# A change to a kernel

A Trainium2 kernel in raw Bass. Each change is traced through the code before it is run; then its result is given, and at the end why.

## The inputs

From the reference program:

~~~python
D_MODEL = 1024
BATCH = 1
SEQ = 512
DEPTH = 2
GRID_W = 64
CTX_LEN = 256
N_MIXERS = 2
N_HEADS = 16
HEAD_DIM = D_MODEL // N_HEADS
WIN_ROWS = 8
WIN_COLS = 16
CONV_WIDTH = 3
MLP_MULT = 4
D_FF = MLP_MULT * D_MODEL
N_CONV_LAYERS = (DEPTH + 1) // 2
N_ATTN_LAYERS = DEPTH // 2
RMS_EPS = 1e-6
NEG_INF = -1e30
ATTN_SCALE = HEAD_DIM ** -0.5
kernel_name = "hybrid_conv_natten_dit_block"
_drawn_inputs = setup_inputs
def setup_inputs(seed: int = 0) -> dict:
    key = jax.random.key(seed)
    ks = jax.random.split(key, 17)
    D = D_MODEL
    def nrm(k, shape, s):
        return jax.random.normal(k, shape, jnp.float32) * s
    return {
        "x": nrm(ks[0], (BATCH, SEQ, D), 1.0),
        "c": nrm(ks[1], (BATCH, D), 1.0),
        "ctx": nrm(ks[2], (BATCH, CTX_LEN, D), 1.0),
        "c_ctx": nrm(ks[3], (D,), 1.0),
        "norm1_g": 1.0 + nrm(ks[4], (DEPTH, D), 0.02),
        "norm2_g": 1.0 + nrm(ks[5], (DEPTH, D), 0.02),
        "ada_w": nrm(ks[6], (DEPTH, D, 6 * D), D ** -0.5),
        "ada_b": nrm(ks[7], (DEPTH, 6 * D), 0.01),
        "conv_in_w": nrm(ks[8], (N_CONV_LAYERS, D, 3 * D), D ** -0.5),
        "conv_w": nrm(ks[9], (N_CONV_LAYERS, CONV_WIDTH, D), CONV_WIDTH ** -0.5),
        "conv_out_w": nrm(ks[10], (N_CONV_LAYERS, D, D), D ** -0.5),
        "attn_qkv_w": nrm(ks[11], (N_ATTN_LAYERS, D, 3 * D), D ** -0.5),
        "attn_rpb": nrm(ks[12], (N_ATTN_LAYERS, N_HEADS, 2 * WIN_ROWS - 1, 2 * WIN_COLS - 1), 0.1),
        "attn_out_w": nrm(ks[13], (N_ATTN_LAYERS, D, D), D ** -0.5),
        "mlp_w1": nrm(ks[14], (DEPTH, D, D_FF), D ** -0.5),
        "mlp_w2": nrm(ks[15], (DEPTH, D_FF, D), D_FF ** -0.5),
        "final_g": 1.0 + nrm(ks[16], (D,), 0.02),
    }
def setup_inputs(seed=0):
    import zlib
    import numpy as np
    out = dict(_drawn_inputs(seed))
    spreads = {}
    factors = {'norm2_g': 3.351, 'attn_rpb': 64.0, 'final_g': 23.506, 'ctx': 64.0, 'c_ctx': 8.0}
    for name, (base, spread) in spreads.items():
        noise = np.random.default_rng([zlib.crc32(name.encode()), seed]).standard_normal(out[name].shape)
        drawn = base * np.exp(spread * noise) if base else spread * noise
        out[name] = __import__('jax').numpy.asarray(drawn.astype(out[name].dtype))
    for name, factor in factors.items():
        out[name] = (out[name] * factor).astype(out[name].dtype)
    return out
~~~

## The kernel

This version passes the check below. Parts that the changes do not touch are left out, as marked.

~~~python
from contextlib import ExitStack
import numpy as np
import concourse.bass as bass
from concourse import mybir
F32 = mybir.dt.float32
F32R = mybir.dt.float32r
ALU = mybir.AluOpType
ACT = mybir.ActivationFunctionType
AX_X = mybir.AxisListType.X
P = 128
D = 1024
KT = D // P
LAT, CTX = 512, 256
TOK = LAT + CTX
ROWS, COLS = 8, 64
# ... lines 16 to 18 left out
CHUNKS = F // D
EPS = 1e-6
MASKED = -1e30
LOWEST = -3.0e38
ATTN_SCALE = DH ** -0.5
# ... lines 24 to 26 left out
U_ATTN = U_MLP[0] + 2 * KT * CHUNKS
U_ATTN_OUT = U_ATTN + 3 * KT
U_MLP[1] = U_ATTN_OUT + KT
UNITS = U_MLP[1] + 2 * KT * CHUNKS
PRO = KT
WIDTH = [24, 32, 32, 24]
KEYS = [[(0, 64), (128, 256)], [(128, 384)], [(256, 512)], [(384, 512), (64, 128)]]
KEY_TILES = [
    [(0, 0, 64, 0), (1, 0, 128, 64)],
    [(1, 0, 128, 0), (2, 0, 128, 128)],
    [(2, 0, 128, 0), (3, 0, 128, 128)],
    [(3, 0, 128, 0), (0, 64, 128, 64)],
# ... lines 39 to 45 stand in the diff
def constants():
    ident = np.eye(P, dtype=np.float32)
# ... lines 48 to 56 left out
NCONST = 2 * P + 96
def free(view, dims):
    return bass.AP(view.tensor, view.offset, [list(view.ap[0])] + dims)
def build(nc, x, c, ctx, c_ctx, norm1_g, norm2_g, ada_w, ada_b, conv_in_w, conv_w, conv_out_w,
          attn_qkv_w, attn_rpb, attn_out_w, mlp_w1, mlp_w2, final_g, consts, out):
    base = (nc.sbuf_base + 63) // 64 * 64
    def at(name, shape, dt, word):
        assert base + 4 * (word + int(np.prod(shape[1:]))) <= nc.sbuf_usable_end, name
        return nc.alloc_sbuf_tensor_at(name, shape, dt, offset=base + 4 * word)
    o_x = 0
    o_h = o_x + KT * TOK
    o_g = o_h + 2 * KT * TOK
    o_s = o_g + 2 * KT * TOK
    o_wr = o_s + 6400
    o_ar = o_wr + 2 * KT * P
    o_wh = o_ar + 2 * KT * P
    o_wl = o_wh + 4 * KT * P
    o_acc = o_wl + 4 * KT * P
# ... lines 75 to 81 stand in the diff
    PRA = at("param_rows_a", [80, P], F32, o_h + KT * TOK)
    PRB = at("param_rows_b", [96, P], F32, o_h + KT * TOK + P)
# ... lines 84 to 86 left out
    GH_ = at("g_hi", [P, KT, TOK], F32R, o_g)
    GL_ = at("g_lo", [P, KT, TOK], F32R, o_g + KT * TOK)
    ADAF = at("ada_first", [P, KT, 2 * D], F32, o_g)
    OH = at("o_hi", [P, KT, LAT], F32R, o_g)
    OL = at("o_lo", [P, KT, LAT], F32R, o_g + KT * LAT)
    QH = at("q_hi", [P, 2, LAT], F32R, o_g + 2 * KT * LAT)
    QL = at("q_lo", [P, 2, LAT], F32R, o_g + 2 * KT * LAT + 2 * LAT)
    PTH = at("pt_hi", [P, 4, 2 * P], F32R, o_g + 2 * KT * LAT + 4 * LAT)
# ... lines 95 to 102 stand in the diff
    GF = at("conv_g", [P, 2, TOK], F32, o_s + 6 * TOK + 32)
    RR = at("relu", [P, 2, TOK], F32, o_s)
    AA = at("relu2", [P, 2, TOK], F32, o_s + 2 * TOK)
    T1 = at("normed", [P, 2, TOK], F32, o_s)
    HF = at("modulated", [P, 2, TOK], F32, o_s + 2 * TOK)
    AROW = at("ada_first_rows", [2, 4, 512], F32, o_s + 2 * TOK)
    SQ = at("squares", [P, 2, TOK], F32, o_s + 4096)
# ... lines 110 to 112 left out
    WH = at("w_hi", [P, 4, KT, P], F32R, o_wh)
    WL = at("w_lo", [P, 4, KT, P], F32R, o_wl)
    AC = at("ada_acc", [P, 2, 2, 512], F32, o_acc)
    DI = at("inv_diag", [P, TOK // P, P], F32, o_acc)
    EE = at("probs", [P, 2, 2, 512], F32, o_acc)
# ... lines 118 to 122 left out
    MSKR = at("window_masks", [P, 3, 32], F32R, w)
    w += 96
    ONES = at("ones", [P, P], F32, w)
    w += P
    PT_ = at("params", [P, 176], F32, w)
    w += 176
    ADA = at("ada", [P, 2, 2, 48], F32, w)
    w += 192
    AM = at("scale_terms", [P, 4, 2, KT], F32, w)
# ... lines 132 to 145 stand in the diff
    with ExitStack() as es:
        PS = es.enter_context(nc.psum_tensor("ps", [P, 4, 1024], F32))
        PSB = PS[:, :, :].rearrange("p s (b n) -> p (s b) n", b=2)
        def sem(name):
            return es.enter_context(nc.semaphore(name))
        x_in = [sem(f"x_in{t}") for t in range(TOK // P)]
        pa_in, pb_in, const_in, rpb_in, scratch_in = map(sem, ("pa_in", "pb_in", "const_in", "rpb_in", "scratch_in"))
# ... lines 153 to 159 stand in the diff
        hi_done, lo_done, units_done, act_evac, dve_evac = map(sem, (
            "hi_done", "lo_done", "units_done", "act_evac", "dve_evac"))
        ada_used, ada_red, ada_step, ada_set, am_set = map(sem, (
            "ada_used", "ada_red", "ada_step", "ada_set", "am_set"))
        sq_done, ss_done, ms_done, rms_done, rec_done, diag_done, inv_done = map(sem, (
# ... lines 165 to 171 stand in the diff
        y_out, yt_mm, row_done = map(sem, ("y_out", "yt_mm", "row_done"))
        block = es.enter_context(nc.Block())
# ... lines 174 to 176 left out
        def evac_counts(phase, i, s):
# ... lines 178 to 182 left out
            a, d = {"mlp0": (2 + KT, PRO + 3 * KT), "mlp1": (2 + KT + CHUNKS * KT, PRO + (4 + CHUNKS) * KT),
                    "attn_out": (2 + KT + CHUNKS * KT, PRO + (3 + CHUNKS) * KT)}[phase]
# ... lines 185 to 190 stand in the diff
        ADA_CONV = [[] for _ in range(12)]
        for b_, first in enumerate((0, 2, 5, 8)):
# ... lines 193 to 199 left out
        def _(sp):
# ... lines 201 to 210 left out
            def load(phase, i, s, src):
                u = unit_index(phase, i, s)
                sp.wait_ge(lo_done, u + 1)
                sp.dma_start(WR[:, s % 2, :, :], src).then_inc(w_in[s % 2], 16)
# ... lines 215 to 223 left out
            def mlp(layer, phase):
                w1 = mlp_w1[layer].rearrange("(k p) n -> p k n", p=P)
                w2 = mlp_w2[layer].rearrange("(k p) n -> p k n", p=P)
                with sp.Fori(0, CHUNKS) as i:
                    for s in range(KT):
                        load(phase, i, s, w1[:, :, bass.ds(i * D + s * P, P)])
                    for s in range(KT):
# ... lines 231 to 244 stand in the diff
            mlp(1, "mlp1")
            for k in range(KT):
                sp.wait_ge(row_done, k + 1)
                sp.dma_start(out[0].rearrange("(t p) n -> p t n", p=P)[:, :, k * P:(k + 1) * P],
                             OUTB[:, k, :, :]).then_inc(out_done, 16)
            sp.wait_ge(out_done, 16 * KT)
        @block.gpsimd
        def _(pool):
# ... lines 253 to 277 left out
                        n += 1
            with pool.Fori(0, 4) as i:
# ... lines 280 to 286 stand in the diff
        @block.tensor
        def _(pe):
            def unit_mms(slot, wslots, hi, lo, tok, ready=None):
                segs = SEG[tok]
                for k in range(KT):
                    for p_ in range(3):
                        wt, rt = ((WH, hi), (WL, hi), (WH, lo))[p_]
                        if ready and p_ != 1:
                            pe.wait_ge(ready[p_ // 2], ready[2] + k + 1)
                        for sl, ws in zip(slot, wslots):
                            for a, b in segs:
                                mm = pe.matmul(PS[:, sl, a:b], wt[:, ws, k, :], rt[:, k, a:b],
                                               start=(k == 0 and p_ == 0), stop=(k == KT - 1 and p_ == 2))
                            if k == KT - 1 and p_ == 2:
                                mm.then_inc(units_done, 1)
            def wait_unit(phase, i, s):
                u = unit_index(phase, i, s)
                pe.wait_ge(lo_done, u + 3)
# ... lines 305 to 322 left out
            def norm(n, tok):
                pe.wait_ge(ss_done, 6 * (n + 1))
                for sq in (SS, SQ[:, 1, :]):
                    if sq is not SS:
                        pe.wait_ge(sq_done, KT * (n + 1))
                    for g, (a, b) in enumerate(SEG[tok]):
                        for t in range(a // P, b // P):
                            mm = pe.matmul(PS[:, 2, g * 512 + t:g * 512 + t + 1], sq[:, t * P:(t + 1) * P], ONES[:, 0:1],
                                           start=(sq is SS and t == a // P), stop=(sq is not SS), skip_group_check=True)
                        if sq is not SS:
                            mm.then_inc(ms_done, 1)
# ... lines 334 to 394 left out
            def mlp(layer, phase, tok, norm_no):
                with pe.Fori(0, CHUNKS) as i:
                    for s in range(2 * KT):
# ... lines 398 to 406 left out
                        else:
# ... lines 408 to 414 left out
                            else:
                                unit_mms([s % 4], [s % 4], GH_, GL_, tok)
# ... lines 417 to 514 stand in the diff
            norm_inverse(3, LAT)
            mlp(1, "mlp1", LAT, 3)
            norm(4, LAT)
            norm_inverse(4, LAT)
            for k in range(KT):
# ... lines 520 to 522 left out
                for t in range(LAT // P):
                    mm = pe.transpose(PS[:, k % 2, t * P:(t + 1) * P], HF[:, k % 2, t * P:(t + 1) * P], IDN)
                mm.then_inc(yt_mm, 1)
        @block.scalar
        def _(act):
            for r, src in ((40, conv_w[0].rearrange("j (k p) -> (j k) p", p=P)),
                           (64, c.rearrange("b (k p) -> (b k) p", p=P)), (72, c_ctx.rearrange("(k p) -> k p", p=P))):
                act.dma_start(PRA[r:r + src.shape[0], :], src).then_inc(pa_in, 16)
            act.dma_start(CO[:, :], consts).then_inc(const_in, 16)
            for t in range(1, TOK // P, 2):
                src = x[0, t * P:(t + 1) * P, :] if t < 4 else ctx[0, (t - 4) * P:(t - 3) * P, :]
# ... lines 534 to 542 stand in the diff
                half = {"conv_in": i * 6, "conv_out": U_CONV_OUT // 2, "mlp0": U_MLP[0] // 2 + i * 8,
                        "attn": U_ATTN // 2 + i * 6, "attn_out": U_ATTN_OUT // 2,
                        "mlp1": U_MLP[1] // 2 + i * 8}[phase] + (s + 2) // 2
                split_hi((u, half), (s + 2) % 4)
            def squares(n, k, wait, tok):
# ... lines 548 to 550 left out
                dst = SS if k == 0 else SQ[:, k % 2, :]
# ... lines 552 to 560 left out
            def norm(n, tok, ada):
                if ada is not None:
                    act.wait_ge(am_set, 2 * (n + 1))
                for k in range(KT):
                    act.wait_ge(t1_done, n * KT + k + 1)
                    if ada is None:
                        if k >= 2:
                            act.wait_ge(yt_mm, k - 1)
                        act.activation(HF[:, k % 2, 0:LAT], T1[:, k % 2, 0:LAT], ACT.Copy,
                                       scale=PT_[:, 32 + k:33 + k]).then_inc(y_out, 1)
                        continue
                    layer, sh = ada
                    if k >= 2:
                        act.wait_ge(h_done, n * KT + k - 1)
                    for cond, (a, b) in enumerate(SEG[tok]):
                        ins = act.activation(HH[:, k, a:b], T1[:, k % 2, a:b], ACT.Identity,
                                             bias=ADA[:, layer, cond, sh + k:sh + k + 1], scale=AM[:, n, cond, k:k + 1])
                    ins.then_inc(h_hi, 1)
                    act.activation(HF[:, k % 2, 0:LAT], T1[:, k % 2, 0:LAT], ACT.Identity,
                                   bias=ADA[:, layer, 0, sh + k:sh + k + 1], scale=AM[:, n, 0, k:k + 1]).then_inc(hf_lat, 1)
# ... lines 581 to 619 left out
            def mlp(layer, phase, tok, norm_next):
                tiles = KT + layer * CHUNKS * KT
                def chunk(i, last):
                    for s in range(2 * KT):
                        if not (last and layer == 1 and s >= 2 * KT - 2):
                            split_ahead(phase, i, s)
                        if s < KT:
# ... lines 627 to 634 left out
                            act.activation(RR[:, s % 2, 0:tok], PS[:, s % 4, 0:tok], ACT.Relu).then_inc(act_evac, 1)
                            act.wait_ge(act_evac, evac_counts(phase, i, s + 1)[0])
                            act.activation(GH_[:, s, 0:tok], RR[:, s % 2, 0:tok], ACT.Square).then_inc(g_hi, 1)
                        elif last:
                            squares(norm_next, s - KT, (dve_evac, evac_counts(phase, i, s + 1)[1]), tok)
# ... lines 640 to 687 stand in the diff
            root(3, LAT)
# ... lines 689 to 693 left out
        def _(dve):
            def split_lo(u, slot):
# ... lines 696 to 701 stand in the diff
                if k == 0 or k == KT - 1:
# ... lines 703 to 706 left out
                dve.tensor_tensor(SS[:, 0:tok], SS[:, 0:tok], SQ[:, k % 2, 0:tok], ALU.add).then_inc(ss_done, 1)
            def norm(n, tok, ada, meanwhile=None):
# ... lines 709 to 780 left out
            def ada_out(slot, tile):
                for cond in range(2):
                    dve.tensor_tensor(ADA[:, 0, cond, bass.ds(tile, 4)], PS[:, slot, TOK + 4 * cond:TOK + 4 * cond + 4],
                                      PT_[:, bass.ds(tile + 80, 4)], ALU.add).then_inc(ada_set, 1)
            def residual(slot, k, layer, gate, tok, by_column=False):
# ... lines 786 to 789 left out
                ins = dve.scalar_tensor_tensor(xk, y, ADA[:, layer, 0, gate + k:gate + k + 1], xk, ALU.mult, ALU.add)
                if tok > LAT:
# ... lines 792 to 798 stand in the diff
                dve.tensor_copy(XL[:, k, :], PS[:, k % 4, 0:LAT])
                dve.tensor_copy(XC[:, k, :], PS[:, k % 4, LAT:TOK]).then_inc(dve_evac, 1)
                if k == 1:
                    dve.wait_ge(silu_e, 1)
                    dve.tensor_scalar(CT[:, 1, :], CT[:, 0, :], 1.0, None, ALU.add).then_inc(silu_d, 1)
                    dve.wait_ge(silu_d, 1)
                    dve.reciprocal(CT[:, 2, :], CT[:, 1, :]).then_inc(silu_r, 1)
# ... lines 806 to 908 left out
            dve.tensor_tensor(ADA[:, 1, :, :], ADA[:, 1, :, :], free(PT_[:, 128:129], [[0, 2], [1, 48]]),
# ... lines 910 to 979 stand in the diff
                residual(s % 4, s, 1, 16, LAT, by_column=True)
# ... lines 981 to 1008 left out
~~~

## The check

Each version is built for the chip and then run in the instruction-level simulator with its race detector on. The run must end, and the outputs must be finite and agree with the reference within bounds. A version can fail by a data race, a semaphore race, a deadlock, NaN or inf, wrong values, a read of memory that it has not written, or a refusal by the build. The simulator fills memory that was never written with NaN and refuses most reads of bytes that still belong to an earlier tile. The race detector takes semaphore waits and drains, with what follows from them, as order. Queue order serves between TensorE's matmuls and transposes, except in the row-tile case below; on another engine it does not order a compute instruction's write after an earlier compute instruction's read, whatever the distance. It also counts as data races, when nothing orders them, two engines on one PSUM bank and 32-partition quadrant, reads included; two matmuls from different row tiles of one tiling mode into one bank and quadrant; and two Pool instructions in which different Q7 cores both read or both write the same 16 partitions, the cores being counted from each operand's start partition. A wait on an engine's compute instruction covers its earlier compute instructions. Most reads of SBUF or PSUM bytes last written under another tensor's name are refused, padding included.

## Change 1, to the kernel above

~~~diff
--- before.py
+++ after.py
@@ -39,7 +39,12 @@
 ]
 Q_ORDER = [(0, 64, 0), (128, 512, 64), (64, 128, 448)]
 MASK_OF = [0, 1, 1, 2]
-GROUPS, GH = 4, 4
+GROUPS = 4
+PARTS = {0: [("q", 1)], 1: [("k_lat", 1), ("k_ctx", 1)], 2: [("q", 2)], 3: [("k_lat", 2)], 4: [("k_ctx", 2)],
+         5: [("v", 0)], 6: [("v", 1)], 7: [("v", 2)]}
+PARTS_FIRST, PARTS_GROUP = 6, 9
+PARTS_ALL = PARTS_FIRST + PARTS_GROUP * (GROUPS - 1) + 3
+UNIT_PARTS = [1, 3, 4, 6, 9, 9]
 BPITCH = 47
 BHEAD = 15 * BPITCH + 15
 BRUN = ROWS * BPITCH
@@ -75,7 +80,7 @@
     o_misc = o_acc + 2 * 2 * 512
     XL = at("x_latent", [P, KT, LAT], F32, o_x)
     XC = at("x_context", [P, KT, CTX], F32, o_x + KT * LAT)
-    BT = at("bias_rows", [P, GH, BRUN], F32, o_x + KT * LAT)
+    BT = at("bias_rows", [P, 2, 2, BRUN], F32, o_x + KT * LAT)
     HH = at("h_hi", [P, KT, TOK], F32R, o_h)
     HL = at("h_lo", [P, KT, TOK], F32R, o_h + KT * TOK)
     XN = at("x_rows", [P, TOK // P, D], F32, o_h)
@@ -95,8 +100,11 @@
     PTL = at("pt_lo", [P, 4, 2 * P], F32R, o_g + 2 * KT * LAT + 4 * LAT + 8 * P)
     KH = at("k_hi", [P, 2, TOK], F32R, o_s)
     KL = at("k_lo", [P, 2, TOK], F32R, o_s + 2 * TOK)
-    VH = at("v_hi", [P, 6, 2 * P], F32R, o_s + 4 * TOK)
-    VL = at("v_lo", [P, 6, 2 * P], F32R, o_s + 4 * TOK + 12 * P)
+    o_end = o_misc + NCONST + 2 * P + 96 + 496
+    v_at = [[[o_s + 4 * TOK + 12 * P * part + 4 * P * b for b in range(3)] for part in range(2)],
+            [[o_ar, o_ar + 4 * P, o_ar + 8 * P], [o_ar + 12 * P, o_x + KT * LAT + 4 * BRUN, o_end]]]
+    VH, VL = ([[at(f"v_{what}{buf}_{b}", [P, 2, 2 * P], F32R, v_at[buf][part][b]) for b in range(3)]
+               for buf in range(2)] for part, what in enumerate(("hi", "lo")))
     CS_ = at("conv_c", [P, 2, TOK], F32, o_s)
     UU = at("conv_u", [P, 2, TOK + 8], F32, o_s + 2 * TOK)
     YY = at("conv_y", [P, 2, TOK + 8], F32, o_s + 4 * TOK + 16)
@@ -132,14 +140,14 @@
     w += 64
     CSI = at("silu_c", [P, KT, 2], F32, w)
     w += 16
-    CT = at("silu_tmp", [P, 3, 16], F32, w)
-    w += 48
+    CT = at("silu_tmp", [P, 3, 16], F32, o_acc + 1024)
     JUNK = at("unused_copy", [P, 2, P], F32, o_s + 4 * TOK)
     RMS = at("rms", [P, 2, 8], F32, w)
     w += 16
     EPSC = at("epsilon", [P, 1], F32, w)
     w += 8
     SM = at("softmax_small", [P, 2, 5, 2], F32, w)
+    assert w <= o_end
     IDN = CO[:, 0:P]
     scratch = nc.dram_tensor("rpb_scratch", (HEADS, BHEAD), F32).ap()
     bias_rows = nc.dram_tensor("bias_rows_dram", (P, HEADS, BRUN), F32).ap()
@@ -153,7 +161,8 @@
         af_in = [sem(f"ada_first_in{k}") for k in range(KT)]
         w_in = [sem(f"w_in{s}") for s in range(2)]
         a_in = [sem(f"ada_in{s}") for s in range(2)]
-        rows_in, bias_in, out_done = map(sem, ("rows_in", "bias_in", "out_done"))
+        rows_in, out_done = map(sem, ("rows_in", "out_done"))
+        bias_in = [sem(f"bias_in{b}") for b in range(2)]
         ones_set, rpb_zero, rpb_rev, par_t, sel_set, silu_e, silu_d, silu_r, silu_done, af_mm, af_rows = map(sem, (
             "ones_set", "rpb_zero", "rpb_rev", "par_t", "sel_set", "silu_e", "silu_d", "silu_r", "silu_done",
             "ada_first_mm", "ada_first_rows"))
@@ -165,7 +174,7 @@
             "sq_done", "ss_done", "ms_done", "rms_done", "rec_done", "diag_done", "inv_done"))
         t1_done, hf_lat, hf_ctx, h_hi, h_done = map(sem, ("t1_done", "hf_lat", "hf_ctx", "h_hi", "h_done"))
         y_done, y_mid, g_hi, g_done, a_done = map(sem, ("y_done", "y_mid", "g_hi", "g_done", "a_done"))
-        qk_hi, v_mm, v_hi, qkv_done = map(sem, ("qk_hi", "v_mm", "v_hi", "qkv_done"))
+        part_mm, part_hi, part_done = map(sem, ("part_mm", "part_hi", "part_done"))
         s_mm, m_ctx, m_all, m_neg, e_done, r_done, p_done, pt_mm, pt_hi, pt_done, o_mm, o_hi, o_done = map(sem, (
             "s_mm", "m_ctx", "m_all", "m_neg", "e_done", "r_done", "p_done", "pt_mm", "pt_hi", "pt_done",
             "o_mm", "o_hi", "o_done"))
@@ -185,6 +194,14 @@
             if phase == "attn_out":
                 return a, d + s
             return a + i * KT + min(max(s, 0), KT), d + i * KT + min(s, 0) + max(s - KT, 0)
+        def part_count(g, n):
+            return PARTS_FIRST + PARTS_GROUP * g + sum(len(PARTS[m]) for m in range(n))
+        def parts(g, n):
+            return [part for part in PARTS[n] if g < GROUPS - 1 or part[1] == 1 and part[0] != "v"]
+        def parts_of_unit(u):
+            return (1, 3, 6, 6)[u] if u < 4 else PARTS_FIRST + PARTS_GROUP * ((u - 4) // 6) + UNIT_PARTS[(u - 4) % 6]
+        def item_pair(g, n):
+            return 2 * g + n // 4
         def unit_index(phase, i, s):
             return {"conv_in": U_CONV_IN + i * 12, "conv_out": U_CONV_OUT, "mlp0": U_MLP[0] + i * 16,
                     "attn": U_ATTN + i * 12, "attn_out": U_ATTN_OUT, "mlp1": U_MLP[1] + i * 16}[phase] + s
@@ -231,14 +248,33 @@
                         load(phase, i, KT + s, w2[:, bass.ds(i * KT, KT), s * P:(s + 1) * P])
             mlp(0, "mlp0")
             qkv = attn_qkv_w[0].rearrange("(k p) n -> p k n", p=P)
+            def bias_rows_load(pair):
+                if pair >= 2:
+                    sp.wait_ge(m_neg, 4 * (pair - 1))
+                sp.dma_start(BT[:, pair % 2, :, :], bias_rows[:, 2 * pair:2 * pair + 2, :]).then_inc(bias_in[pair % 2], 16)
+            def load_qkv(u, what, tile):
+                load("attn", 0, u, qkv[:, :, what * D + tile * P:what * D + (tile + 1) * P])
+            load_qkv(0, 0, 0)
+            load_qkv(1, 1, 0)
+            load_qkv(2, 2, 0)
+            load_qkv(3, 2, 1)
             sp.wait_ge(rows_in, 16 * ROWS)
-            with sp.Fori(0, 2) as i:
-                for gg in range(2):
-                    for s in range(6):
-                        load("attn", i, 6 * gg + s, qkv[:, :, bass.ds(i * 4 * P + (2 * gg + s % 2) * P + (s // 2) * D, P)])
-                    sp.wait_ge(h_done, 3 * KT)
-                    sp.wait_ge(m_neg, 16 * i + 8 * gg + 1)
-                    sp.dma_start(BT[:, :, :], bias_rows[:, bass.ds(i * 2 * GH + gg * GH, GH), :]).then_inc(bias_in, 16)
+            sp.wait_ge(h_done, 3 * KT)
+            bias_rows_load(0)
+            bias_rows_load(1)
+            for g in range(GROUPS):
+                u = 4 + 6 * g
+                load_qkv(u, 0, 2 * g + 1)
+                load_qkv(u + 1, 1, 2 * g + 1)
+                if g < GROUPS - 1:
+                    load_qkv(u + 2, 0, 2 * g + 2)
+                if g:
+                    bias_rows_load(2 * g + 1)
+                if g < GROUPS - 1:
+                    load_qkv(u + 3, 1, 2 * g + 2)
+                    load_qkv(u + 4, 2, 2 * g + 2)
+                    bias_rows_load(2 * g + 2)
+                    load_qkv(u + 5, 2, 2 * g + 3)
             aout = attn_out_w[0].rearrange("(k p) n -> p k n", p=P)
             for s in range(KT):
                 load("attn_out", 0, s, aout[:, :, s * P:(s + 1) * P])
@@ -280,7 +316,7 @@
                 for n in range(8):
                     j = n % 4
                     keys = ROWS * WIDTH[j] + CTX
-                    pool.wait_ge(r_done, i * 8 + n + 2)
+                    pool.wait_ge(r_done, i * 8 + n + 1)
                     e = EE[:, n % 2, :, 0:keys]
                     pool.tensor_tensor(e, e, free(SM[:, n % 2, 4, 0:1], [[1, 2], [0, keys]]), ALU.mult)\
                         .then_inc(p_done, 1)
@@ -417,98 +453,115 @@
             mlp(0, "mlp0", TOK, 1)
             norm(2, TOK)
             norm_inverse(2, TOK)
-            def scores(i, gg, n):
-                pp, j = n // 4, n % 4
-                wide = WIDTH[j]
-                loc = ROWS * wide
-                if n >= 2:
-                    pe.wait_ge(e_done, 16 * i + 8 * gg + n - 1)
+            def scores(g, n):
+                pair, j, item = item_pair(g, n), n % 4, 8 * g + n
+                loc = ROWS * WIDTH[j]
+                if j == 0:
+                    pe.wait_ge(part_done, PARTS_FIRST // 2 if pair == 0 else
+                               part_count(g, 2) if pair % 2 else part_count(g - 1, 5))
+                if item >= 2:
+                    pe.wait_ge(e_done, item - 1)
                 for hh in range(2):
                     bank = PSB[:, 2 * (n % 2) + hh, :]
                     rows = slice(64 * hh, 64 * hh + 64)
                     pe.matmul(bank[:, 0:loc], SELR[rows, :],
-                              free(MSKR[rows, MASK_OF[j], 0:wide], [[1, wide], [0, ROWS]]),
+                              free(MSKR[rows, MASK_OF[j], 0:WIDTH[j]], [[1, WIDTH[j]], [0, ROWS]]),
                               start=True, stop=False, skip_group_check=True)
                     for p_, (qt, kt) in enumerate(((QH, KH), (QH, KL), (QL, KH))):
-                        q = qt[rows, pp, P * j:P * (j + 1)]
+                        q = qt[rows, pair % 2, P * j:P * (j + 1)]
                         at_ = 0
                         for a, b in KEYS[j]:
-                            pe.matmul(bank[:, at_:at_ + b - a], q, kt[rows, pp, a:b], start=False, stop=False,
+                            pe.matmul(bank[:, at_:at_ + b - a], q, kt[rows, pair % 2, a:b], start=False, stop=False,
                                       skip_group_check=True)
                             at_ += b - a
-                        mm = pe.matmul(bank[:, loc:loc + CTX], q, kt[rows, pp, LAT:TOK],
+                        mm = pe.matmul(bank[:, loc:loc + CTX], q, kt[rows, pair % 2, LAT:TOK],
                                        start=False, stop=(p_ == 2), skip_group_check=True)
                 mm.then_inc(s_mm, 1)
-            def transposes(i, gg, n):
-                j = n % 4
-                wide = WIDTH[j]
-                pe.wait_ge(p_done, 16 * i + 8 * gg + n + 1)
-                if n >= 1:
-                    pe.wait_ge(pt_done, 16 * i + 8 * gg + n + 1)
+            def transposes(g, n):
+                j, item = n % 4, 8 * g + n
+                pe.wait_ge(p_done, item + 1)
+                if item >= 1:
+                    pe.wait_ge(pt_done, item)
                 for t in range(4):
                     for hh in range(2):
-                        e = EE[:, n % 2, hh, :]
-                        first = KEY_TILES[j][t][3] if t < 2 else ROWS * wide + (t - 2) * P
-                        src = e[:, first:first + P]
-                        mm = pe.transpose(PS[:, 2, (2 * t + hh) * P:(2 * t + hh + 1) * P], src, IDN)
+                        first = KEY_TILES[j][t][3] if t < 2 else ROWS * WIDTH[j] + (t - 2) * P
+                        mm = pe.transpose(PS[:, 2, (2 * t + hh) * P:(2 * t + hh + 1) * P],
+                                          EE[:, n % 2, hh, first:first + P], IDN)
                 mm.then_inc(pt_mm, 1)
-            def values(i, gg, n):
-                pp, j = n // 4, n % 4
-                pe.wait_ge(pt_done, 16 * i + 8 * gg + n + 2)
-                if n >= 2:
-                    pe.wait_ge(o_done, 16 * i + 8 * gg + n - 1 + 1)
+            def values(g, n):
+                j, item = n % 4, 8 * g + n
+                pe.wait_ge(pt_done, item + 1)
+                if item >= 1:
+                    pe.wait_ge(o_done, item)
                 tiles = [kt[:3] for kt in KEY_TILES[j]] + [(4, 0, P), (5, 0, P)]
                 for t, (vt, r0, r1) in enumerate(tiles):
                     for p_, (a, b) in enumerate(((VH, PTH), (VH, PTL), (VL, PTH))):
-                        mm = pe.matmul(PSB[:, 6 + n % 2, 0:2 * P], a[r0:r1, vt, pp * P:(pp + 1) * P], b[r0:r1, t, :],
+                        mm = pe.matmul(PSB[:, 6, 0:2 * P],
+                                       a[g % 2][vt // 2][r0:r1, vt % 2, n // 4 * P:(n // 4 + 1) * P], b[r0:r1, t, :],
                                        start=(t == 0 and p_ == 0), stop=(t == 3 and p_ == 2), skip_group_check=True)
                 mm.then_inc(o_mm, 1)
+            def qk_parts(parts_, ready=None):
+                for k in range(KT):
+                    for p_ in range(3):
+                        wt, rt = ((WH, HH), (WL, HH), (WH, HL))[p_]
+                        if ready and p_ != 1:
+                            pe.wait_ge(ready[p_ // 2], ready[2] + k + 1)
+                        for bank, ws, a, b in parts_:
+                            mm = pe.matmul(PSB[:, bank, 0:b - a], wt[:, ws, k, :], rt[:, k, a:b],
+                                           start=(k == 0 and p_ == 0), stop=(k == KT - 1 and p_ == 2))
+                            if k == KT - 1 and p_ == 2:
+                                mm.then_inc(part_mm, 1)
+            def v_part(bank, ws, third):
+                for t in range(2):
+                    tt = 2 * third + t
+                    for k in range(KT):
+                        for p_, (ht, wt) in enumerate(((HH, WH), (HL, WH), (HH, WL))):
+                            mm = pe.matmul(PSB[:, bank, t * 2 * P:(t + 1) * 2 * P], ht[:, k, tt * P:(tt + 1) * P],
+                                           wt[:, ws:ws + 2, k, :], start=(k == 0 and p_ == 0),
+                                           stop=(k == KT - 1 and p_ == 2), skip_group_check=True)
+                mm.then_inc(part_mm, 1)
+            def part(g, what, which, count):
+                u = 4 + 6 * g + {"q": 2 * which - 2, "k_lat": 2 * which - 1, "k_ctx": 2 * which - 1, "v": 4}[what]
+                wait_unit("attn", 0, u + (what == "v"))
+                pe.wait_ge(part_done, count)
+                if what == "v":
+                    v_part(7, u % 4, which)
+                else:
+                    a, b = {"q": (0, LAT), "k_lat": (0, LAT), "k_ctx": (LAT, TOK)}[what]
+                    qk_parts([(7, u % 4, a, b)])
             pe.wait_ge(sel_set, 2)
-            with pe.Fori(0, 2) as i:
-                for gg in range(2):
-                    for s in range(4):
-                        wait_unit("attn", i, 6 * gg + s)
-                        if s == 0:
-                            pe.wait_ge(r_done, 16 * i + 8 * gg + 1)
-                            pe.wait_ge(dve_evac, PRO + (3 + CHUNKS) * KT)
-                        if s == 2:
-                            pe.wait_ge(pt_done, 16 * i + 8 * gg + 1)
-                        if s == 3:
-                            pe.wait_ge(o_done, 16 * i + 8 * gg + 1)
-                        unit_mms([s], [(6 * gg + s) % 4], HH, HL, LAT if s < 2 else TOK,
-                                 (h_hi, h_done, 2 * KT) if s == 0 else None)
-                    wait_unit("attn", i, 6 * gg + 5)
-                    a = (6 * gg + 4) % 4
-                    for t in range(6):
-                        if t == 0:
-                            pe.wait_ge(qkv_done, 14 * i + 7 * gg + 1)
-                        if t == 4:
-                            pe.wait_ge(qkv_done, 14 * i + 7 * gg + 2)
-                        for k in range(KT):
-                            for p_, (ht, wt) in enumerate(((HH, WH), (HL, WH), (HH, WL))):
-                                mm = pe.matmul(PSB[:, t // 2, (t % 2) * 256:(t % 2) * 256 + 256], ht[:, k, t * P:(t + 1) * P],
-                                               wt[:, a:a + 2, k, :], start=(k == 0 and p_ == 0),
-                                               stop=(k == KT - 1 and p_ == 2), skip_group_check=True)
-                        if t % 2:
-                            mm.then_inc(v_mm, 1)
-                    pe.wait_ge(v_mm, 6 * i + 3 * gg + 3)
-                    pe.nop().then_inc(units_done, 1)
-                    pe.nop().then_inc(units_done, 1)
-                    pe.wait_ge(qkv_done, 14 * i + 7 * gg + 7)
-                    scores(i, gg, 0)
-                    scores(i, gg, 1)
-                    for n in range(8):
-                        transposes(i, gg, n)
-                        if n + 2 < 8:
-                            scores(i, gg, n + 2)
-                        values(i, gg, n)
+            pe.wait_ge(dve_evac, PRO + (3 + CHUNKS) * KT)
+            wait_unit("attn", 0, 1)
+            qk_parts([(0, 0, 0, LAT), (2, 1, 0, LAT), (3, 1, LAT, TOK)], (h_hi, h_done, 2 * KT))
+            wait_unit("attn", 0, 3)
+            v_part(4, 2, 0)
+            scores(0, 0)
+            v_part(5, 2, 1)
+            scores(0, 1)
+            v_part(6, 2, 2)
+            for g in range(GROUPS):
+                for n in range(8):
+                    ahead = parts(g, n)
+                    if n == 0:
+                        pe.wait_ge(part_done, part_count(g, 0))
+                    transposes(g, n)
+                    if ahead:
+                        part(g, *ahead[0], part_count(g, n))
+                    values(g, n)
+                    if 8 * g + n + 2 < 8 * GROUPS:
+                        scores(*divmod(8 * g + n + 2, 8))
+                    if len(ahead) > 1:
+                        part(g, *ahead[1], part_count(g, n) + 1)
+                    if g == GROUPS - 1 and n == 1:
+                        pe.wait_ge(part_mm, PARTS_ALL)
+                        pe.nop().then_inc(units_done, U_ATTN_OUT - U_ATTN)
             for s in range(KT):
                 wait_unit("attn_out", 0, s)
                 if s == 0:
-                    pe.wait_ge(e_done, 32)
-                if s < 4:
-                    pe.wait_ge(o_done, 32 + 1)
-                else:
+                    pe.wait_ge(e_done, 8 * GROUPS)
+                    pe.wait_ge(part_done, PARTS_ALL)
+                    pe.wait_ge(o_done, 8 * GROUPS)
+                if s >= 4:
                     wait_slot("attn_out", 0, s)
                 unit_mms([s % 4], [s % 4], OH, OL, LAT)
             norm(3, LAT)
@@ -534,9 +587,12 @@
                 act.dma_start(XN[:, t, :], src).then_inc(x_in[t], 16)
             for k in range(1, KT, 2):
                 act.dma_start(ADAF[:, k, :], ada_w[0, k * P:(k + 1) * P, 0:2 * D]).then_inc(af_in[k], 16)
-            def split_hi(u, slot):
+            def split_hi(u, slot, used=None):
                 act.wait_ge(w_in[slot % 2], 16 * u[1] + 16)
-                act.wait_ge(units_done, u[0] + PRO - 3)
+                if used:
+                    act.wait_ge(part_mm, used)
+                else:
+                    act.wait_ge(units_done, u[0] + PRO - 3)
                 act.activation(WH[:, slot, :, :], WR[:, slot % 2, :, :], ACT.Copy).then_inc(hi_done, 1)
             def split_ahead(phase, i, s):
                 u = unit_index(phase, i, s + 2)
@@ -640,48 +696,69 @@
                 with act.Fori(0, CHUNKS - 1) as i:
                     chunk(i, False)
                 chunk(CHUNKS - 1, True)
+            def split_attn(u):
+                split_hi((U_ATTN + u, (U_ATTN + u) // 2), u % 4, parts_of_unit(u - 4) if u >= 4 else None)
             mlp(0, "mlp0", TOK, 2)
             root(2, TOK)
+            split_attn(2)
             norm(2, TOK, (1, 0))
-            with act.Fori(0, 2) as i:
-                for gg in range(2):
-                    def exps(n):
-                        keys = ROWS * WIDTH[n % 4] + CTX
-                        act.wait_ge(m_neg, 16 * i + 8 * gg + n + 2)
-                        for hh in range(2):
-                            ins = act.activation(EE[:, n % 2, hh, 0:keys], PSB[:, 2 * (n % 2) + hh, 0:keys], ACT.Exp,
-                                                 bias=SM[:, n % 2, 2, hh:hh + 1], accum_out=SM[:, n % 2, 3, hh:hh + 1])
-                        ins.then_inc(e_done, 1)
-                    for s in range(4):
-                        split_ahead("attn", i, 6 * gg + s)
-                        act.wait_ge(units_done, PRO + U_ATTN + 12 * i + 6 * gg + s + 1)
-                        if s < 2:
-                            for a, b, to in Q_ORDER:
-                                ins = act.activation(QH[:, s, to:to + b - a], PS[:, s, a:b], ACT.Copy, scale=ATTN_SCALE)
-                            ins.then_inc(qk_hi, 1)
-                        else:
-                            act.activation(KH[:, s - 2, :], PS[:, s, 0:TOK], ACT.Copy).then_inc(qk_hi, 1)
-                    for b in range(3):
-                        act.wait_ge(v_mm, 6 * i + 3 * gg + b + 1)
-                        act.activation(VH[:, 2 * b:2 * b + 2, :], PSB[:, b, :].rearrange("p (t n) -> p t n", t=2),
-                                       ACT.Copy).then_inc(v_hi, 1)
-                    exps(0)
-                    exps(1)
-                    split_ahead("attn", i, 6 * gg + 4)
-                    split_ahead("attn", i, 6 * gg + 5)
-                    for n in range(8):
-                        pp, j = n // 4, n % 4
-                        act.wait_ge(pt_mm, 16 * i + 8 * gg + n + 1)
-                        act.activation(PTH[:, :, :].rearrange("p t n -> p (t n)"), PS[:, 2, :], ACT.Copy).then_inc(pt_hi, 1)
-                        if n + 2 < 8:
-                            exps(n + 2)
-                        act.wait_ge(o_mm, 16 * i + 8 * gg + n + 1)
-                        for hh in range(2):
-                            rows = slice(64 * hh, 64 * hh + 64)
-                            dst = OH[rows, bass.ds(i * 4 + 2 * gg + pp, 1), P * j:P * (j + 1)]
-                            ins = act.activation(dst.rearrange("p a n -> p (a n)"),
-                                                 PSB[rows, 6 + n % 2, hh * P:(hh + 1) * P], ACT.Copy)
-                        ins.then_inc(o_hi, 1)
+            split_attn(3)
+            def exps(g, n):
+                keys = ROWS * WIDTH[n % 4] + CTX
+                act.wait_ge(m_neg, 8 * g + n + 1)
+                for hh in range(2):
+                    ins = act.activation(EE[:, n % 2, hh, 0:keys], PSB[:, 2 * (n % 2) + hh, 0:keys], ACT.Exp,
+                                         bias=SM[:, n % 2, 2, hh:hh + 1], accum_out=SM[:, n % 2, 3, hh:hh + 1])
+                ins.then_inc(e_done, 1)
+            def take_hi(what, which, g, count, bank):
+                act.wait_ge(part_mm, count)
+                if what == "v":
+                    if g >= 2:
+                        act.wait_ge(o_mm, 8 * (g - 1))
+                    act.activation(VH[g % 2][which][:, :, :], PSB[:, bank, :].rearrange("p (t n) -> p t n", t=2),
+                                   ACT.Copy).then_inc(part_hi, 1)
+                    return
+                if which >= 2:
+                    act.wait_ge(s_mm, 4 * (which - 1))
+                if what == "q":
+                    for a, b, to in Q_ORDER:
+                        ins = act.activation(QH[:, which % 2, to:to + b - a], PSB[:, bank, a:b], ACT.Copy, scale=ATTN_SCALE)
+                    ins.then_inc(part_hi, 1)
+                else:
+                    a, b = (0, LAT) if what == "k_lat" else (LAT, TOK)
+                    act.activation(KH[:, which % 2, a:b], PSB[:, bank, 0:b - a], ACT.Copy).then_inc(part_hi, 1)
+            take_hi("q", 0, 0, 1, 0)
+            take_hi("k_lat", 0, 0, 2, 2)
+            take_hi("k_ctx", 0, 0, 3, 3)
+            split_attn(4)
+            take_hi("v", 0, 0, 4, 4)
+            exps(0, 0)
+            split_attn(5)
+            take_hi("v", 1, 0, 5, 5)
+            take_hi("v", 2, 0, 6, 6)
+            for g in range(GROUPS):
+                for n in range(8):
+                    item = 8 * g + n
+                    act.wait_ge(pt_mm, item + 1)
+                    act.activation(PTH[:, :, :].rearrange("p t n -> p (t n)"), PS[:, 2, :], ACT.Copy).then_inc(pt_hi, 1)
+                    if item + 1 < 8 * GROUPS:
+                        exps(*divmod(item + 1, 8))
+                    ahead = parts(g, n)
+                    if n < 4 and g < GROUPS - 1:
+                        split_attn(6 + 6 * g + n)
+                    elif n in (4, 5):
+                        split_attn(4 + 6 * (g + 1) + n - 4 if g < GROUPS - 1 else U_ATTN_OUT - U_ATTN + n - 4)
+                    if ahead:
+                        what, which = ahead[0]
+                        take_hi(what, which + (0 if what == "v" else 2 * g), g + 1, part_count(g, n) + 1, 7)
+                    act.wait_ge(o_mm, item + 1)
+                    for hh in range(2):
+                        rows = slice(64 * hh, 64 * hh + 64)
+                        ins = act.activation(OH[rows, item_pair(g, n), P * (n % 4):P * (n % 4 + 1)],
+                                             PSB[rows, 6, hh * P:(hh + 1) * P], ACT.Copy)
+                    ins.then_inc(o_hi, 1)
+                    if len(ahead) > 1:
+                        take_hi(ahead[1][0], ahead[1][1] + 2 * g, g + 1, part_count(g, n) + 2, 7)
             for s in range(KT):
                 split_ahead("attn_out", 0, s)
                 squares(3, s, (dve_evac, PRO + (3 + CHUNKS) * KT + s + 1), LAT)
@@ -696,6 +773,8 @@
                 dve.wait_ge(hi_done, u + 1)
                 dve.tensor_tensor(WL[:, slot, :, :], WR[:, slot % 2, :, :], WH[:, slot, :, :].bitcast(F32),
                                   ALU.subtract).then_inc(lo_done, 1)
+            def split_attn(u):
+                split_lo(U_ATTN + u, u % 4)
             def split_ahead(phase, i, s):
                 split_lo(unit_index(phase, i, s + 2), (s + 2) % 4)
             def sums(n, k, tok):
@@ -792,7 +871,7 @@
                     ins = dve.scalar_tensor_tensor(XC[:, k, :], PS[:, slot, LAT:TOK],
                                                    ADA[:, layer, 1, gate + k:gate + k + 1], XC[:, k, :], ALU.mult, ALU.add)
                 ins.then_inc(dve_evac, 1)
-            for what in (lo_done, lo_done, ada_used, ada_used, a_done, a_done, m_neg, r_done, pt_done, o_done):
+            for what in (lo_done, lo_done, ada_used, ada_used, a_done, a_done):
                 dve.engine_nop().then_inc(what, 1)
             for k in range(KT):
                 dve.wait_ge(units_done, k + 1)
@@ -910,70 +989,83 @@
                               ALU.add).then_inc(ada_set, 1)
             scale_terms(2, 1, KT, 8, 18 + 49 + 16)
             scale_terms(3, 1, 3 * KT, 32, 18 + 49 + 16)
-            norm(2, TOK, (1, 0))
-            with dve.Fori(0, 2) as i:
-                for gg in range(2):
-                    def maxima(n):
-                        wide = WIDTH[n % 4]
-                        loc = ROWS * wide
-                        item = 16 * i + 8 * gg + n
-                        b0 = 2 * (n % 2)
-                        dve.wait_ge(s_mm, item + 1)
-                        dve.reduce_max(SM[:, n % 2, 0, :], PSB[:, b0:b0 + 2, loc:loc + CTX], AX_X,
-                                       negate=True).then_inc(m_ctx, 1)
-                        for hh in range(2):
-                            s_loc = PSB[:, b0 + hh, 0:loc].rearrange("p (c r) -> p c r", r=ROWS)
-                            last = BRUN - 1 - (8 if n % 4 == 0 else 0)
-                            bias = free(BT[:, 2 * (n // 4) + hh, last:last + 1], [[-1, wide], [-BPITCH, ROWS]])
-                            dve.tensor_tensor_reduce(s_loc, s_loc, bias, 1.0, LOWEST, ALU.add,
-                                                     ALU.max, SM[:, n % 2, 1, hh:hh + 1]).then_inc(m_all, 1)
-                        dve.wait_ge(m_all, 32 * i + 16 * gg + 2 * n + 2)
-                        dve.wait_ge(m_ctx, item + 1)
-                        dve.scalar_tensor_tensor(SM[:, n % 2, 2, :], SM[:, n % 2, 1, :], -1.0, SM[:, n % 2, 0, :],
-                                                 ALU.mult, ALU.min).then_inc(m_neg, 1)
-                    def recip(n):
-                        dve.wait_ge(e_done, 16 * i + 8 * gg + n + 1)
-                        dve.reciprocal(SM[:, n % 2, 4, :], SM[:, n % 2, 3, :]).then_inc(r_done, 1)
-                    for s in range(4):
-                        split_ahead("attn", i, 6 * gg + s)
-                        dve.wait_ge(qk_hi, 8 * i + 4 * gg + s + 1)
-                        if s < 2:
-                            for a, b, to in Q_ORDER:
-                                ins = dve.scalar_tensor_tensor(
-                                    QL[:, s, to:to + b - a], PS[:, s, a:b], ATTN_SCALE,
-                                    QH[:, s, to:to + b - a].bitcast(F32), ALU.mult, ALU.subtract)
-                            ins.then_inc(qkv_done, 1)
-                        else:
-                            dve.tensor_tensor(KL[:, s - 2, :], PS[:, s, 0:TOK], KH[:, s - 2, :].bitcast(F32),
-                                              ALU.subtract).then_inc(qkv_done, 1)
-                    for b in range(3):
-                        dve.wait_ge(v_hi, 6 * i + 3 * gg + b + 1)
-                        dve.tensor_tensor(VL[:, 2 * b:2 * b + 2, :], PSB[:, b, :].rearrange("p (t n) -> p t n", t=2),
-                                          VH[:, 2 * b:2 * b + 2, :].bitcast(F32), ALU.subtract).then_inc(qkv_done, 1)
-                    dve.wait_ge(bias_in, 32 * i + 16 * gg + 16)
-                    maxima(0)
-                    recip(0)
-                    maxima(1)
-                    split_ahead("attn", i, 6 * gg + 4)
-                    split_ahead("attn", i, 6 * gg + 5)
-                    for n in range(8):
-                        pp, j = n // 4, n % 4
-                        dve.wait_ge(pt_hi, 16 * i + 8 * gg + n + 1)
-                        dve.tensor_tensor(PTL[:, :, :].rearrange("p t n -> p (t n)"), PS[:, 2, :],
-                                          PTH[:, :, :].bitcast(F32).rearrange("p t n -> p (t n)"),
-                                          ALU.subtract).then_inc(pt_done, 1)
-                        if n + 1 < 8:
-                            recip(n + 1)
-                        if n + 2 < 8:
-                            maxima(n + 2)
-                        dve.wait_ge(o_hi, 16 * i + 8 * gg + n + 1)
-                        for hh in range(2):
-                            rows = slice(64 * hh, 64 * hh + 64)
-                            ft = bass.ds(i * 4 + 2 * gg + pp, 1)
-                            lo, hi = (o.rearrange("p a n -> p (a n)") for o in
-                                      (OL[rows, ft, P * j:P * (j + 1)], OH[rows, ft, P * j:P * (j + 1)].bitcast(F32)))
-                            ins = dve.tensor_tensor(lo, PSB[rows, 6 + n % 2, hh * P:(hh + 1) * P], hi, ALU.subtract)
-                        ins.then_inc(o_done, 1)
+            norm(2, TOK, (1, 0), lambda: split_attn(2))
+            split_attn(3)
+            def maxima(g, n):
+                wide, pair, item = WIDTH[n % 4], item_pair(g, n), 8 * g + n
+                loc = ROWS * wide
+                b0 = 2 * (n % 2)
+                if n % 4 == 0:
+                    dve.wait_ge(bias_in[pair % 2], 16 * (pair // 2 + 1))
+                dve.wait_ge(s_mm, item + 1)
+                dve.reduce_max(SM[:, n % 2, 0, :], PSB[:, b0:b0 + 2, loc:loc + CTX], AX_X,
+                               negate=True).then_inc(m_ctx, 1)
+                for hh in range(2):
+                    s_loc = PSB[:, b0 + hh, 0:loc].rearrange("p (c r) -> p c r", r=ROWS)
+                    last = BRUN - 1 - (8 if n % 4 == 0 else 0)
+                    bias = free(BT[:, pair % 2, hh, last:last + 1], [[-1, wide], [-BPITCH, ROWS]])
+                    dve.tensor_tensor_reduce(s_loc, s_loc, bias, 1.0, LOWEST, ALU.add,
+                                             ALU.max, SM[:, n % 2, 1, hh:hh + 1]).then_inc(m_all, 1)
+                dve.wait_ge(m_all, 2 * item + 2)
+                dve.wait_ge(m_ctx, item + 1)
+                dve.scalar_tensor_tensor(SM[:, n % 2, 2, :], SM[:, n % 2, 1, :], -1.0, SM[:, n % 2, 0, :],
+                                         ALU.mult, ALU.min).then_inc(m_neg, 1)
+            def recip(g, n):
+                dve.wait_ge(e_done, 8 * g + n + 1)
+                dve.reciprocal(SM[:, n % 2, 4, :], SM[:, n % 2, 3, :]).then_inc(r_done, 1)
+            def take_lo(what, which, g, count, bank):
+                dve.wait_ge(part_hi, count)
+                if what == "v":
+                    dve.tensor_tensor(VL[g % 2][which][:, :, :], PSB[:, bank, :].rearrange("p (t n) -> p t n", t=2),
+                                      VH[g % 2][which][:, :, :].bitcast(F32), ALU.subtract).then_inc(part_done, 1)
+                elif what == "q":
+                    for a, b, to in Q_ORDER:
+                        ins = dve.scalar_tensor_tensor(
+                            QL[:, which % 2, to:to + b - a], PSB[:, bank, a:b], ATTN_SCALE,
+                            QH[:, which % 2, to:to + b - a].bitcast(F32), ALU.mult, ALU.subtract)
+                    ins.then_inc(part_done, 1)
+                else:
+                    a, b = (0, LAT) if what == "k_lat" else (LAT, TOK)
+                    dve.tensor_tensor(KL[:, which % 2, a:b], PSB[:, bank, 0:b - a], KH[:, which % 2, a:b].bitcast(F32),
+                                      ALU.subtract).then_inc(part_done, 1)
+            take_lo("q", 0, 0, 1, 0)
+            take_lo("k_lat", 0, 0, 2, 2)
+            take_lo("k_ctx", 0, 0, 3, 3)
+            split_attn(4)
+            take_lo("v", 0, 0, 4, 4)
+            maxima(0, 0)
+            recip(0, 0)
+            split_attn(5)
+            take_lo("v", 1, 0, 5, 5)
+            take_lo("v", 2, 0, 6, 6)
+            for g in range(GROUPS):
+                for n in range(8):
+                    item = 8 * g + n
+                    if item + 1 < 8 * GROUPS:
+                        maxima(*divmod(item + 1, 8))
+                    dve.wait_ge(pt_hi, item + 1)
+                    dve.tensor_tensor(PTL[:, :, :].rearrange("p t n -> p (t n)"), PS[:, 2, :],
+                                      PTH[:, :, :].bitcast(F32).rearrange("p t n -> p (t n)"),
+                                      ALU.subtract).then_inc(pt_done, 1)
+                    if item + 1 < 8 * GROUPS:
+                        recip(*divmod(item + 1, 8))
+                    ahead = parts(g, n)
+                    if n < 4 and g < GROUPS - 1:
+                        split_attn(6 + 6 * g + n)
+                    elif n in (4, 5):
+                        split_attn(4 + 6 * (g + 1) + n - 4 if g < GROUPS - 1 else U_ATTN_OUT - U_ATTN + n - 4)
+                    if ahead:
+                        what, which = ahead[0]
+                        take_lo(what, which + (0 if what == "v" else 2 * g), g + 1, part_count(g, n) + 1, 7)
+                    dve.wait_ge(o_hi, item + 1)
+                    for hh in range(2):
+                        rows = slice(64 * hh, 64 * hh + 64)
+                        cols = slice(P * (n % 4), P * (n % 4 + 1))
+                        ins = dve.tensor_tensor(OL[rows, item_pair(g, n), cols], PSB[rows, 6, hh * P:(hh + 1) * P],
+                                                OH[rows, item_pair(g, n), cols].bitcast(F32), ALU.subtract)
+                    ins.then_inc(o_done, 1)
+                    if len(ahead) > 1:
+                        take_lo(ahead[1][0], ahead[1][1] + 2 * g, g + 1, part_count(g, n) + 2, 7)
             for s in range(KT):
                 split_ahead("attn_out", 0, s)
                 dve.wait_ge(units_done, PRO + U_ATTN_OUT + s + 1)
~~~

### Trace

1. The hunks in order.
 - Constants: `PARTS`, `PARTS_FIRST` = 6, `PARTS_GROUP` = 9, `PARTS_ALL` = 6+27+3 = 36, `UNIT_PARTS`; `GH` goes.
 - Buffers: `BT` becomes [P,2,2,376]. `VH`/`VL` become 12 tensors in `o_s`, `o_ar`, the `XC` area and `o_end`. `CT` moves to `o_acc + 1024`.
 - Semaphores: `bias_in` per slot; `part_mm`, `part_hi`, `part_done` replace `qk_hi`, `v_mm`, `v_hi`, `qkv_done`.
 - SP: 26 unrolled qkv loads and 8 bias loads.
 - Pool: `r_done` wait falls by 1, matching the dropped pre-increments.
 - PE, ACT, DVE: attention unrolled; bank 7 takes parts, bank 6 values, banks 4 and 5 transposes, banks 0 to 3 scores.

2. Unit count. Old attention had 24 units (3*KT). New: 4 + 6*3 for g = 0..2 gives 22, then g = 3 has u = 22 and 23, total 24. Each `load` has s = u, waiting `lo_done` at u+1 and using slot `s % 2`, so weight slots u%4 and WR slots u%2 agree with `split_attn`.

3. Part counts. n: 0→q(1), 1→k_lat, k_ctx, 2→q(2), 3→k_lat, 4→k_ctx, 5,6,7→v. Sum = 9. For g = 3, `parts` keeps which == 1 and not v: q1, k_lat1, k_ctx1 = 3. The total 36 matches `PARTS_ALL`. Units for g: q1→u=4+6g, k1→+1, q2→+2, k2→+3, v→+4 with `u + 1` waited. The SP order is q, k, q, k, v, v at those same units.

4. Does `split_attn` free weight slots correctly? `parts_of_unit(u-4)`: units 0..3 need parts 1, 3, 6, 6. For unit 4+6g+j: 6+9g+[1,3,4,6,9,9]. q1 = 1; k1 = 3; q2 = 4; k2 = 6; v = 9. This closes the WH overwrite. `split_lo` waits `hi_done`, so WL inherits it.

5. Could ACT's split wait on a part not yet issued by PE? At g, n = 0, ACT does `split_attn(6+6g)`, needing unit 2+6g. For g=0 that is unit 2, 6 parts; the prologue issues v_part 2 before the loop. For g=1, unit 8 = 4+6·0+4 needs 15 parts, all issued at g=0 n=7 before `values`. n=1: unit 7+6g needs unit 3+6g, the same. n=2: unit 8+6g needs 4+6g: 6+9g+1, issued at n=0. n=3: unit 9+6g needs 5+6g: 6+9g+3, issued at the end of n=1. n=4: unit 10+6g needs 6+6g: +4, issued n=2. n=5: unit 11+6g needs 7+6g: +6, issued at n=4 before `values`; but ACT's split precedes `take_hi` there, and at n=5 the k_ctx of n=4 is over. No hold-up.

6. Are the units ready where PE wants them? g=0 n=0 needs unit 4, split in the prologue; `wait_unit` waits `lo_done >= u+3` (two pre-increments). n=1 needs unit 5. n=2 needs unit 6, split n=0. n=3, unit 7, split n=1. n=5 needs units 8 and 9, split n=2, 3. g+1 n=0 needs 10, split n=4. For g=3, n=4 and 5: units 24 and 25, the first `attn_out` pair, waiting parts of units 20 and 21: 20 = 4+12+4 → 6+18+9 = 33; fine. `split_ahead("attn_out",0,0)` then takes unit 26. It waits `units_done >= u+PRO-3`-style values, met by `.then_inc(units_done, U_ATTN_OUT - U_ATTN)`, one increment of 24 at g=3, n=1 after `part_mm >= 36`. Units 0..23 are then finished. Compute increments of 1 are the usual case; the library page says compute semaphores "can increment by 1", which does not forbid 24.

7. Prologue split timing. ACT: `root(2)`, `split_attn(2)`, `norm`, `split_attn(3)`. Units 0 and 1 were split by mlp0's last `split_ahead`. Units 2 and 3 wait `units_done` of u+PRO-3: the tuple is `(U_ATTN+u, (U_ATTN+u)//2)`, and the wait `16*u[1]+16` counts loads on the slot. Old `half` for s+2 = 2 is U_ATTN//2 + 1; the new is (U_ATTN+2)//2, equal as U_ATTN is even. The slot u%4 continues mod 4, since U_ATTN is a multiple of 4 under the old use of `(6*gg+s)%4`. DVE puts `split_attn(2)` in the `meanwhile` of `norm`; its body is left out.

8. The prologue on PE against DVE. scores(0,0) waits `part_done >= 3`. DVE order: parts 1 to 3, `split_attn(4)`, v0, maxima 0, `recip` 0, `split_attn(5)`, v1, v2. `split_attn(4)` needs `hi_done`, ACT's split of unit 4 after `part_mm >= 1`, and the unit-4 load. SP issues unit 4 after `rows_in`, `h_done >= 24` and two bias loads; `load` waits `lo_done >= U_ATTN+5`, meaning units through U_ATTN+2 done (two pre-increments). No cycle: DVE's units 2 and 3 precede. `recip(0,0)` waits `e_done >= 1`; ACT's `exps(0,0)` needs `m_neg >= 1`, set before. scores(0,1) goes to banks 2 and 3, where k_lat and k_ctx stood; its j is 1, with no `part_done` wait, but scores(0,0) on the same queue already waited for 3. V parts 4, 5, 6 use banks 4, 5, 6. Are these free? PE waited `dve_evac >= PRO+(3+CHUNKS)*KT` and norm(2) used PS slot 2 (banks 4, 5); norm_inverse's readers are done by `h_done`, which `qk_parts` waits in full.

9. Steady state. `transposes(0,0)` first waits `part_done >= 6`, freeing banks 4, 5 and 6, then `p_done >= 1`. Item n+1 transposes wait `pt_done >= item`. DVE at item: maxima(item+1), then `pt_hi`. maxima(1) waits s_mm 2, issued in the prologue. maxima(item+1) needs scores(item+1), issued in trip item-1 after `values`. scores(item) waits `e_done >= item-1`, i.e. exps(item-2) finished; but the score banks are also read by maxima, which precede exps. EE slot: exps(item) overwrites EE[n%2] after item-2's transposes; ACT waited pt_mm item before exps(item+1), covering item-1. Pool's write is earlier than the transposes. SM slot 4: recip(item+1) overwrites item-1's value after Pool's read; DVE passed `pt_hi >= item+1`, which follows p_done of that item. SM slot 3, accum_out, at exps(item+1) overwrites item-1's sum: recip(item-1) precedes Pool, p_done and pt_mm. Slot 2 is written by maxima(item+1) while exps(item-1) may read: DVE has already done recip(item), waiting e_done item+1. Closed.

10. PTH and PTL. ACT writes PTH for item at pt_mm item+1, while values(item-1) may read it on PE: ACT waited `o_mm >= item` at the end of the previous trip. DVE writes PTL after `pt_hi`, which inherits it. Banks 4 and 5 are read by ACT then DVE; PE waits `pt_done`. Bank 6: values waits `o_done >= item`. Bank 7: `part_done >= count` before each part; for the second part count+1. Each is serial.

11. Does a per-trip cycle arise? PE trip: transposes, part, values, scores(item+2), part two. values needs pt_done, DVE's before recip and split. The part waits `part_done` of the previous part, taken in earlier DVE trips. scores(item+2) waits e_done item+1: exps(item) came in the previous trip. With j = 0 it waits for `part_count(g,2)` (odd pair, at n = 2 for item n = 4): 6+9g+3. scores(g,4) is issued in trip n=2, after part(q2) there; k_ctx1 was issued in trip 1 and taken in trip 1. scores(g+1,0) is issued at trip n=6 and waits `part_count(g,5)`: q1, k_lat1, k_ctx1, q2, k_lat2, k_ctx2 = 6 parts. All taken by trip 4. SP's bias loads wait m_neg 4·(pair-1): pair 2 after item 3, placed in g=0 among u+4 and u+5; maxima 3 runs in trip 2, while unit 9's split is trip 3. DVE at trip 3 does maxima(4), needing pair 1, loaded. For g=1, `bias_rows_load(3)` waits m_neg 8 after unit 12's load: m_neg 8 comes at trip g=0, n=6; DVE is not yet held for unit 13 until g=1 n=1. Fine. Pair 4 waits m_neg 12, maxima(1,3) at trip n=2; unit 15 is split at n=3. `load(u+4)` before it is split at n=2 after that maxima. Fine.

12. QH/KH slots. `take_hi` which>=2 waits s_mm 4(which-1): which = 2 at g=0 n=2 needs scores 0..3, issued by trip 1. which = 3 (g=1, n=0) needs 8: scores(0,7) is trip 5. Good. DVE's QL/KL follow by `part_hi`. KH and KL under `o_s` overwrite 0..4*TOK, where earlier names `T1`, `HF` stood; written wholly before reading: q both halves by Q_ORDER (64+384... 64, 384, 64 = 512), k_lat and k_ctx cover 768.

13. V buffers. Buffer 0 in `o_s`: 4*TOK + 12P+12P = 3072+3072 = 6144 ≤ 6400. Buffer 1: VH at o_ar, +512, +1024, VL at o_ar+1536, occupying 2048 = 2*KT*P words, exactly AR. VL b1 at o_x + KT*LAT + 1504, 512 words: 2016 ≤ KT*CTX = 2048. VL b2 at o_end, 512 words, guarded by `at`'s assertion. o_end = o_misc + 2P+96+2P+96+496 = o_misc+1200. Misc by count: consts and ones through 704 if CO is NCONST = 352, SELR 128, MSKR 96, ONES 128; PT_ 176, ADA 192, AM 64, CSI 16, RMS 16, EPSC 8 = 472, SM starting 20 words: 492 ≤ 496. The SELR allowance in lines left out fits the 2P. `assert w <= o_end` has w at SM's start, and 4 words remain.

14. Is the total space within the limit? From o_x: 6144+12288+12288+6400+2048+2048+4096+4096+2048 = 51456, plus 1200 = 52656, plus 512 = 53168 words = 212672 bytes. The Trainium skill's SBUF page gives about 208 KiB = 212992 usable on trn2. Spare is under 320 bytes, and base rounding to 64 has to fit in it. Tight, but under.

15. VH reuse: `take_hi` v for g+1 with target index g+1: parameter g passed is g+1; g>=2 waits o_mm 8(g-1): target 2 waits 8, all of group 0. Right. Buffer 1 lands on AR and XC: AR loads of ada layer 1 are consumed before `norm(2)` (ADA layer 1 added), and XC's last reader is norm 2, before `h_done`. ACT writing VH at AR follows `part_mm` after `h_done`. VL b0/b1 are DVE's, following `part_hi`.

16. `CT` at o_acc+1024 lies in the second half of AC ([P,2,2,512], so slot 1) and of DI. DVE writes CT at k==1 of the prologue, CT[:,0] by the ACT silu path. DI is 6*128 = 768 words, clear of it. AC slot 1 is first written by ada accumulation in lines left out, later on DVE; if the reader of CT[2] is ACT or DVE making CSI, `ada_first` matmuls need CSI before norm 0, and the accumulation follows the conv's start. EE slot 1 is far later. The deciding lines are unseen, yet the chain through CSI is natural.

17. OH against the race detector: ACT writes OH after QH etc. in `o_g`; GH_ readers ended with mlp0. `attn_out` waits o_done 32, and wait_slot only for s>=4; banks 0 to 3 are covered by `e_done >= 32`, bank 7 by `part_done`, banks 4, 5 by o_done (DVE's pt_done earlier). PTL `pt_hi` waits are complete.

18. Pool's multiply: `r_done >= 8i+n+1`, with i to 4, gives 32. e_done order is implied. bias DMAs write BT slot while older maxima ended by m_neg. The first two write BT over XC after `h_done`. Each in-flight bias DMA into a BT slot has its own semaphore.

19. Weighing: counts, slots and waits meet. The riskiest new access is VL b2 at `o_end`, under 320 bytes short of the top, where `at`'s assertion must hold at the real base; next is CT inside AC, whose order rests on unprinted lines. No printed line shows a failure, so the forecast is a pass.

Verdict before the run: it passes the check (chance of passing: 72 in 100).

### Result

The version passed the check.

## Why change 1 passed

A near version failed with a data race:

~~~text
RaceCondition: Single-core race (core 0)
WRITE(silu_tmp_109) without proper synchronization with prior op WRITE(ada_first_62) that updates ada_first_in7 to 16, but this WRITE only waited on ada_first_in7 >= 0. The prior op is SDMA packets on HWDGE queue of Activation (qActDynamicHW) engines 0,1,2,3,4,5,6,7,8,9,10,11,12,13,14,15 (#10 on engine 0).
Prior Instruction I-6711 : ACT DMACopy out=[dt.float32@ada_first_62_set+14336:[[16384, 128], [1, 2048]]] in=[dt.float32@in_ada_w_dram_set+5505024:[[6144, 128], [1, 2048]]] queue=qActDynamicHW mode=Copy oob_is_err=True cce_op=AluOpType.bypass single_packet=False ant_dge_precooked=True  update:S[ada_first_in7]+=16
[cut]
~~~

From that version to this one:

~~~diff
--- before.py
+++ after.py
@@ -141,5 +141,5 @@
     CSI = at("silu_c", [P, KT, 2], F32, w)
     w += 16
-    CT = at("silu_tmp", [P, 3, 16], F32, o_s + 3600)
+    CT = at("silu_tmp", [P, 3, 16], F32, o_acc + 1024)
     JUNK = at("unused_copy", [P, 2, P], F32, o_s + 4 * TOK)
     RMS = at("rms", [P, 2, 8], F32, w)
@@ -266,12 +266,13 @@
                 u = 4 + 6 * g
                 load_qkv(u, 0, 2 * g + 1)
-                if g:
-                    bias_rows_load(2 * g + 1)
                 load_qkv(u + 1, 1, 2 * g + 1)
                 if g < GROUPS - 1:
                     load_qkv(u + 2, 0, 2 * g + 2)
+                if g:
+                    bias_rows_load(2 * g + 1)
+                if g < GROUPS - 1:
                     load_qkv(u + 3, 1, 2 * g + 2)
+                    load_qkv(u + 4, 2, 2 * g + 2)
                     bias_rows_load(2 * g + 2)
-                    load_qkv(u + 4, 2, 2 * g + 2)
                     load_qkv(u + 5, 2, 2 * g + 3)
             aout = attn_out_w[0].rearrange("(k p) n -> p k n", p=P)
~~~

The easiest place to break was the move of `CT`. In the starting kernel it had 48 words of its own (`w += 48`); the change takes that space back and puts `CT` inside memory used by others.

The rule comes from the message and the skill's DMA page: data has landed only when the full semaphore increment has arrived. `ADAF` is `[P, KT, 2 * D]` at `o_g`, 16384 words, while `o_s` is only 12288 words above `o_g`. So `ADAF` runs on to `o_s + 4096`. Its k = 7 slice starts at word 14336, the offset in the message, and covers `o_s + 2048` to `o_s + 4096`. The near version's `CT` at `o_s + 3600` lay inside it. The message names exactly this pair: the `silu_tmp` write waited only for `ada_first_in7 >= 0` while the ACT-queue DMA I-6711 was still unordered with it.

`CT = at("silu_tmp", [P, 3, 16], F32, o_acc + 1024)` is `o_s + 19712`, clear of every `ADAF` slice. There it shares words with slot 1 of `AC` and of `EE`, and lies past `DI`'s 768 words. The `AC` users are not printed; the detector reported nothing there. The reordered SP loads do not touch the named pair. The pass settles nothing about a chip.

The trace in hindsight. The forecast was right. Step 16 came nearest: it tested `CT` against `AC`, `DI` and `EE` but never against `ADAF`, the overlap that broke the near version.

Step 1 is false: "26 unrolled qkv loads"; the code issues 4 + 6·3 + 2 = 24, as step 2 says. Step 9 quotes too weak a threshold, though its conclusion holds: "ACT waited pt_mm item before exps(item+1)"; the line is `act.wait_ge(pt_mm, item + 1)`, which is stronger. Step 16 is false where it first puts `CT` in the second half of `DI`: `DI` ends 768 words above `o_acc` and `CT` starts at 1024, as that step's later sentence implies.

The `AC` order in step 16, `CO` and SELR in step 13, and the multiple-of-4 claim in step 7 rested on left-out lines. The pass settles the open doubts for this build and run: the top tensor fits at the real base, the increment of 24 is accepted, and no race was found at `CT`.

To carry over. When a small scratch tensor moves into a shared region, compute the full extent of every tensor aliased there, including one that starts in an earlier region and runs past its end, and check for DMAs into it still in flight.
